# A change to a kernel

A Trainium2 kernel in Tile. Each change is traced through the code before it is run; then its result is given, and at the end why.

## The inputs

From the reference program:

~~~python
D_MODEL = 1024
BATCH = 1
SEQ = 1024
DEPTH = 2
GRID_W = 64
CTX_LEN = 256
N_MIXERS = 2
N_Q_HEADS = 16
N_KV_HEADS = 4
HEAD_DIM = 128
ATTN_WIDTH = N_Q_HEADS * HEAD_DIM
KV_WIDTH = N_KV_HEADS * HEAD_DIM
ATTN_PROJ = 2 * ATTN_WIDTH + 2 * KV_WIDTH
WINDOW = 128
BLOCK = 128
ROPE_BASE = 10000.0
CONV_WIDTH = 2 * D_MODEL
CONV_PROJ = 3 * CONV_WIDTH
CONV_K = 31
EPS = 1e-6
kernel_name = "hybrid_swa_sink_conformer_prefix_dit"
_drawn_inputs = setup_inputs
def setup_inputs(seed: int = 0) -> dict:
    key = jax.random.key(seed)
    ks = jax.random.split(key, 20)
    n_attn = (DEPTH + N_MIXERS - 1) // N_MIXERS
    n_conv = DEPTH // N_MIXERS
    nrm = jax.random.normal
    f32 = jnp.float32
    return {
        "x": nrm(ks[0], (BATCH, SEQ, D_MODEL), f32),
        "c": nrm(ks[1], (BATCH, D_MODEL), f32),
        "ctx": nrm(ks[2], (BATCH, CTX_LEN, D_MODEL), f32),
        "c_ctx": nrm(ks[3], (D_MODEL,), f32),
        "ada_w": nrm(ks[4], (DEPTH, D_MODEL, 3 * D_MODEL), f32) * D_MODEL ** -0.5,
        "ada_b": nrm(ks[5], (DEPTH, 3 * D_MODEL), f32) * 0.01,
        "norm_g": 1.0 + 0.01 * nrm(ks[6], (DEPTH, D_MODEL), f32),
        "attn_w_in": nrm(ks[7], (n_attn, D_MODEL, ATTN_PROJ), f32) * D_MODEL ** -0.5,
        "attn_sink": nrm(ks[8], (n_attn, N_Q_HEADS), f32) * 0.5,
        "attn_w_out": nrm(ks[9], (n_attn, ATTN_WIDTH, D_MODEL), f32) * ATTN_WIDTH ** -0.5,
        "conv_w_in": nrm(ks[10], (n_conv, D_MODEL, CONV_PROJ), f32) * D_MODEL ** -0.5,
        "conv_b_in": nrm(ks[11], (n_conv, CONV_PROJ), f32) * 0.01,
        "conv_dw_w": nrm(ks[12], (n_conv, CONV_K, CONV_WIDTH), f32) * CONV_K ** -0.5,
        "conv_dw_b": nrm(ks[13], (n_conv, CONV_WIDTH), f32) * 0.01,
        "conv_ln_g": 1.0 + 0.01 * nrm(ks[14], (n_conv, CONV_WIDTH), f32),
        "conv_ln_b": nrm(ks[15], (n_conv, CONV_WIDTH), f32) * 0.01,
        "conv_w_out": nrm(ks[16], (n_conv, CONV_WIDTH, D_MODEL), f32) * CONV_WIDTH ** -0.5,
        "final_g": 1.0 + 0.01 * nrm(ks[17], (D_MODEL,), f32),
    }
def setup_inputs(seed=0):
    import zlib
    import numpy as np
    out = dict(_drawn_inputs(seed))
    spreads = {}
    factors = {'ada_b': 5.506,
     'norm_g': 8.0,
     'attn_sink': 8.0,
     'conv_b_in': 54.106,
     'conv_dw_b': 64.0,
     'conv_ln_g': 64.0,
     'conv_ln_b': 64.0,
     'final_g': 31.974}
    for name, (base, spread) in spreads.items():
        noise = np.random.default_rng([zlib.crc32(name.encode()), seed]).standard_normal(out[name].shape)
        drawn = base * np.exp(spread * noise) if base else spread * noise
        out[name] = __import__('jax').numpy.asarray(drawn.astype(out[name].dtype))
    for name, factor in factors.items():
        out[name] = (out[name] * factor).astype(out[name].dtype)
    return out
~~~

## The kernel

This version passes the check below. Parts that the changes do not touch are left out, as marked.

~~~python
from contextlib import ExitStack
from collections import deque
import numpy as np
import concourse.bass as bass
import concourse.tile as tile
from concourse import mybir
from concourse._compat import with_exitstack
F32 = mybir.dt.float32
F32R = mybir.dt.float32r
AF = mybir.ActivationFunctionType
ALU = mybir.AluOpType
P = 128
D = 1024
T = 1024
CT = 256
KT = D // P
NH = 16
NG = 4
HD = 128
AW = NH * HD
KW = NG * HD
CW = 2 * D
NJ = CW // P
TAPS = 31
EPS = 1e-6
SCALE = HD ** -0.5
NEG = -1.0e30
TB = T // P
ADA_FP = ()
FILL = 12
DEFER = 6
EARLY = 2
FIRST = 5
EARLY_ROWS = 7
EARLY_FROM = 3
KEEP = 8
BYBLOCK = 3
ZV = (1, 4, 7)
P_COST = 1.5
D_COST = 0.75
JSPLIT = 15
ZFROM = 8
EA = 2
LOWS = 5
LATE_FROM = 7
LN_AT = (1, 6, 7)
LN1_AT = ((0, 2), (1, 0), (1, 1))
class Pages:
    def __init__(self, pool, n, tag, words):
        self.pool, self.tag, self.words = pool, tag, words
        self.free_ = deque(range(n))
        self.at = {}
        self.count = 0
    def alloc(self, dt, shape=None, name="pg"):
        if not self.free_:
            raise RuntimeError(str([t[1].name for t in self.at.values()]))
        i = self.free_.popleft()
        self.count += 1
        t = self.pool.tile([P] + list(shape or [self.words]), dt, tag=f"{self.tag}{i}",
                           name=f"{name}_{self.tag}_{self.count}", bufs=1)
        self.at[id(t)] = (i, t)
        return t
    def free(self, *ts):
        for t in ts:
            i, _ = self.at.pop(id(t))
            self.free_.append(i)
class InOrder:
    def __init__(self, tc, eng):
        self.tc, self.eng, self.on = tc, eng, False
    def __getattr__(self, name):
        f = getattr(self.eng, name)
        def call(*a, **k):
            r = f(*a, **k)
            return self.tc.keep_in_program_order(r) if self.on else r
        return call
# ... lines 76 to 83 left out
):
    nc = tc.nc
    V, A, G, PE, SY = (InOrder(tc, e) for e in (nc.vector, nc.scalar, nc.gpsimd, nc.tensor, nc.sync))
    def pin(which):
        for k, e in zip("VAGPS", (V, A, G, PE, SY)):
            e.on = k in which
    PSUM = bass.MemoryType.PSUM
    cpool = ctx_stack.enter_context(tc.tile_pool(name="cpool", bufs=1))
    pgpool = ctx_stack.enter_context(tc.tile_pool(name="pages", bufs=1))
    hfpool = ctx_stack.enter_context(tc.tile_pool(name="halves", bufs=1))
    ps = ctx_stack.enter_context(tc.tile_pool(name="ps", bufs=2, space=PSUM))
    dr = ctx_stack.enter_context(tc.tile_pool(name="dr", bufs=1, space=bass.MemoryType.DRAM))
    pg = Pages(pgpool, 45, "page", 1024)
    hp = Pages(hfpool, 6, "half", 528)
    uid = [0]
    def nm(s):
        uid[0] += 1
        return f"{s}_{uid[0]}"
    def ps_s():
        return ps.tile([P, 1024], F32, tag="s", name=nm("pss"), bufs=2)
    oflip = [0]
    def ps_o(i=None):
        if i is None:
            oflip[0] ^= 1
            i = oflip[0]
        return ps.tile([P, 512], F32, tag=f"o{i}", name=nm("pso"), bufs=1)
    def ps_g():
        return ps.tile([P, 512], F32, tag="g", name=nm("psg"), bufs=2)
    flip = [0]
    def ps_og():
        flip[0] ^= 1
        return ps_o() if flip[0] else ps_g()
    def ctile(shape, dt, name):
        return cpool.tile(shape, dt, tag=name, name=name, bufs=1)
    def small(shape, dt=F32, name="sm", bufs=2):
        return cpool.tile(shape, dt, tag=f"{name}", name=nm(name), bufs=bufs)
    def act(out, in_, func, **kw):
        return A.activation(out=out, in_=in_, func=func, **kw)
    def tt(eng, out, a, b, op):
        return eng.tensor_tensor(out=out, in0=a, in1=b, op=op)
    def stt(out, in0, scalar, in1, op0, op1):
        return V.scalar_tensor_tensor(out=out, in0=in0, scalar=scalar, in1=in1, op0=op0, op1=op1)
    def split_lo(eng, lo, full, hi):
        return tt(eng, lo, full, hi.bitcast(F32), ALU.subtract)
    idsel = ctile([P, P + 2], F32, "ident")
    ident, sel = idsel[:, 0:P], idsel[:, P:P + 2]
# ... lines 130 to 134 left out
    pthi = ctile([P, 22, P], F32R, "pthi")
    ptlo = ctile([P, 22, P], F32R, "ptlo")
    crow_pg = hp.alloc(F32, None, "crow")
    crow = crow_pg[0:48, 0:P]
    SY.dma_start(out=crow, in_=k_rows)
    SY.dma_start(out=idsel, in_=k_ident)
    G.memset(ones, 1.0)
    def rstd_of(ssum, n, width, part=None):
        return rstd_end(rstd_root(ssum, n, width, part), width)
    def rstd_root(ssum, n, width, part=None):
        ms = small([P, width], name=f"ms{width}")
        if part is None:
            V.tensor_scalar(out=ms, in0=ssum, scalar1=1.0 / n, scalar2=EPS, op0=ALU.mult, op1=ALU.add)
        else:
            stt(ms, ssum, 1.0 / n, part, ALU.mult, ALU.add)
        sq = small([P, width], name=f"sq{width}")
        act(sq, ms, AF.Sqrt)
        return ms, sq
    def rstd_end(roots, width):
        ms, sq = roots
        r = small([P, width], name=f"rr{width}")
        V.reciprocal(r, sq)
        q = small([P, width], name=f"rq{width}")
        stt(q, r, -0.5, r, ALU.mult, ALU.mult)
        tt(V, q, q, ms, ALU.mult)
        r2 = small([P, width], name=f"r2{width}")
        stt(r2, q, 1.5, r, ALU.add, ALU.mult)
        return r2
    def mm3(o, wh, wl, rh, rl, start, stop):
        PE.matmul(o, wh, rh, start=start, stop=False)
        PE.matmul(o, wh, rl, start=False, stop=False)
        PE.matmul(o, wl, rh, start=False, stop=stop)
    class WStream:
        def __init__(self, srcs, nraw=2, lo_eng=None, hp=False):
            self.hp = hp
            self.srcs = srcs
            self.raw, self.hl = {}, {}
            self.nl = self.ns = 0
            self.nraw = nraw
            self.lo_eng = lo_eng or (lambda i: V)
        def load(self):
            if self.nl >= len(self.srcs) or self.nl - self.ns >= self.nraw:
                return
            i = self.nl
            r = pg.alloc(F32, [KT, P], "wraw")
            SY.dma_start(out=r, in_=self.srcs[i])
            self.raw[i] = r
            self.nl += 1
        def split(self, between=None):
# ... lines 184 to 192 left out
            else:
                act(h, r, AF.Copy)
                if between:
                    between()
# ... lines 197 to 204 left out
        def need(self, i):
            while self.ns <= i:
                self.load()
                self.split()
            return self.hl[i]
        def done(self, i):
            pg.free(*self.hl.pop(i))
    def wcol(c0):
        return k_win[c0 // P]
    wk = [wcol(AW + g * P) for g in range(NG)]
    wv = [wcol(AW + KW + g * P) for g in range(NG)]
    chunks = []
    cidx = {}
    def add_chunk(key, src):
        cidx[key] = len(chunks)
        chunks.append(src)
    for key, src in (("k", 0), wk[0]), (("q", 0), wcol(0)), (("v", 0), wv[0]):
        add_chunk(key, src)
    for h in range(NH):
        add_chunk(("z", h), wcol(AW + 2 * KW + h * P))
        if h + 1 < NH:
            add_chunk(("q", h + 1), wcol((h + 1) * P))
        if h % 4 == 3 and h + 1 < NH:
            add_chunk(("k", h // 4 + 1), wk[h // 4 + 1])
            add_chunk(("v", h // 4 + 1), wv[h // 4 + 1])
    wsA = WStream(chunks, nraw=4, lo_eng=lambda i: V if i < 4 else G)
    R = {}
    araw = {}
    def ada_load(kt):
        if kt % 2 == 0:
            R[kt // 2] = hp.alloc(F32, None, "arow")
        araw[kt] = [pg.alloc(F32, [4, 256], "araw") for _ in range(2)]
        for i in range(2):
            SY.dma_start(out=araw[kt][i], in_=k_ada[kt, i])
    def load_rows(src, n):
        ts = [pg.alloc(F32, [1024], "x") for _ in range(n)]
        for i in range(n):
            SY.dma_start(out=ts[i], in_=src[i * P:(i + 1) * P, :])
        return ts
    zer_pg = hp.alloc(F32, None, "zer")
    zer_r = pg.alloc(F32R, [1024], "zerr")
    zer = zer_pg[:, 0:512]
    G.memset(zer, 0.0)
    V.tensor_copy(zer_r[:, 0:512], zer)
    idle = ps_s()[:, 0:512]
    def spin(n):
        for _ in range(n):
            PE.matmul(idle, zer_r[:, 0:P], zer_r[:, 0:512], start=True, stop=True)
    PE.on = True
# ... lines 254 to 260 left out
    for kt in range(2, 6):
        ada_load(kt)
    cs = ctile([P, 40], F32, "cs")[:, 0:16]
    tp = ps_g()
    PE.transpose(tp[:, 0:48], crow, ident[0:48, 0:48])
    act(cs, tp[:, 0:16], AF.Silu)
    V.tensor_copy(vt[:, 96:112], tp[:, 16:32])
    bcol = ctile([P, 16], F32, "bcol")
    V.tensor_copy(bcol[:, 0:8], tp[:, 32:40])
    V.tensor_scalar(out=bcol[:, 8:16], in0=tp[:, 40:48], scalar1=1.0, scalar2=None, op0=ALU.add)
    hp.free(crow_pg)
    xs1 = load_rows(x[0, 512:1024], 4)
    ada_load(6)
    ada_load(7)
    cx = load_rows(ctx[0], 2)
    vec_pg = pg.alloc(F32, [P], "vecs")
    SY.dma_start(out=vec_pg, in_=k_vecs)
    xt1 = [pg.alloc(F32, [2, 512], "xt") for _ in range(4)]
    for i in range(4):
        SY.dma_start(out=xt1[i], in_=k_xt[i])
    act(small([P, 1], name="warm", bufs=1), cs[:, 0:1], AF.Sqrt, scale=0.0)
    for t in (pthi, ptlo):
        for b in (0, 21):
            V.tensor_copy(t[:, b], zer[:, 0:P])
    c32 = pg.alloc(F32, [KT, 32], "c32")
    csv = cs.rearrange("p (r k) -> p k r", r=2)
    G.memset(c32, 0.0)
    V.tensor_copy(c32[:, :, 0:2], csv)
    hp.free(zer_pg)
    def square(t, ss, eng):
        junk = pg.alloc(F32, [1024], "junk")
        if eng is A:
            act(junk, t, AF.Square, accum_out=ss)
        else:
            V.tensor_tensor_reduce(out=junk, in0=t, in1=t, scale=1.0, scalar=0.0, op0=ALU.mult, op1=ALU.add,
                                   accum_out=ss)
        pg.free(junk)
    def sums(ts, engs):
        ss = small([P, len(ts)], name=f"ssx{len(ts)}", bufs=2)
        for i, eng in enumerate(engs):
            square(ts[i], ss[:, i:i + 1], eng)
        return ss
    def scale_rows(ts, r, engs):
        for i, eng in enumerate(engs):
            if eng is A:
                act(ts[i], ts[i], AF.Copy, scale=r[:, i:i + 1])
            else:
                eng.tensor_scalar(out=ts[i], in0=ts[i], scalar1=r[:, i:i + 1], scalar2=1.0, op0=ALU.mult, op1=ALU.mult)
# ... lines 309 to 311 left out
    def modulated(psrc, dsts, s, b, n, lo_eng, twice=False):
# ... lines 313 to 319 left out
        for dh, dl, view in dsts:
            if twice is not True:
                act(dh, view(f), AF.Copy)
            split_lo(lo_eng, dl, view(f), dh)
        pg.free(f)
    def ada_mm(kt):
        o = ps_o(0)[:, 0:256]
        for i in range(2):
            for k in range(4):
                PE.matmul(o[32 * k:32 * k + 32], c32[:, 4 * i + k, :], araw[kt][i][:, k], start=i == 0, stop=i == 1,
                          tile_position=(0, 32 * k))
        pg.free(*araw.pop(kt))
        if kt == KT - 1:
            pg.free(c32)
        return o
    def ada_row(kt):
        o = ada_mm(kt)
        V.tensor_copy(R[kt // 2][:, kt % 2 * 256:kt % 2 * 256 + 256], o)
    def ada_cols(kt):
        rw, m = R[kt // 2], mods[kt]
        cps = ps_o(1)
        for j in range(2):
            c0 = kt % 2 * 256 + j * P
            PE.matmul(cps[:, 2 * j:2 * j + 2], rw[:, c0:c0 + P], sel, start=True, stop=True)
        if kt % 2:
            hp.free(R.pop(kt // 2))
        with tc.high_priority():
            V.tensor_scalar(out=m[:, 0], in0=cps[:, 0:2], scalar1=bcol[:, kt:kt + 1], scalar2=None, op0=ALU.add)
            V.tensor_scalar(out=m[:, 1], in0=cps[:, 2:4], scalar1=bcol[:, 8 + kt:9 + kt], scalar2=vt[:, 96 + kt:97 + kt],
                            op0=ALU.add, op1=ALU.mult)
    def turn(ts, kt, bank):
        tp = bank()
        for i in range(len(ts)):
            PE.transpose(tp[:, i * P:(i + 1) * P], ts[i][:, kt * P:(kt + 1) * P], ident)
        return tp
    def turn_scaled(kt, done=0, between=None):
        tp = ps_g()
        for i in range(4):
            if between and i == 3:
                between()
            o, b = tp[:, i * P:(i + 1) * P], xs0[i][:, kt * P:(kt + 1) * P]
            if i < done:
                PE.transpose(o, b, ident)
            else:
                PE.matmul(o, b, dg[:, i], start=True, stop=True)
        return tp
    def x_tile(tp, kt, half, eng):
        Hh.append(pg.alloc(F32R, [1024], "hh"))
        Hl.append(pg.alloc(F32R, [1024], "hl"))
        sl = slice(half * 512, half * 512 + 512)
        m = mods[kt]
        with tc.high_priority():
            modulated(tp, [(Hh[kt][:, sl], Hl[kt][:, sl], lambda f: f[:, 0:512])], m[:, 1, 0:1], m[:, 0, 0:1], 512, eng, True)
    xf1 = {}
    def x_f(kt):
        xf1[kt] = f = pg.alloc(F32, [1024], "hf")
        stt(f[:, 0:512], xt1[kt // 2][:, kt % 2], mods[kt][:, 1, 0:1], rb1, ALU.mult, ALU.mult)
        if kt % 2:
            pg.free(xt1[kt // 2])
    def x_h(kt):
        act(Hh[kt][:, 512:1024], xf1[kt][:, 0:512], AF.Identity, bias=mods[kt][:, 0, 0:1])
    def x_l(kt):
        stt(Hl[kt][:, 512:1024], xf1[kt][:, 0:512], mods[kt][:, 0, 0:1], Hh[kt][:, 512:1024].bitcast(F32), ALU.add,
            ALU.subtract)
        pg.free(xf1.pop(kt))
    def c_tile(kt, bank):
        m = mods[kt]
        if kt % 4 == 0:
            Hc.append((pg.alloc(F32R, [4, CT], "hch"), pg.alloc(F32R, [4, CT], "hcl")))
        h, l = (t[:, kt % 4] for t in Hc[kt // 4])
        modulated(turn(cx, kt, bank)[:, 0:CT], [(h, l, lambda f: f[:, 0:CT])], m[:, 1, 1:2], m[:, 0, 1:2], CT, V, "A")
        if kt == KT - 1:
            pg.free(*cx)
    def x_mm(kt, half, acc, which, parts=range(3)):
        sl = slice(half * 512, half * 512 + 512)
        for n in which:
            w = wsA.hl[n]
            for p in parts:
                PE.matmul(acc[n], w[p // 2][:, kt], (Hl if p == 1 else Hh)[kt][:, sl],
                          start=kt == 0 and p == 0, stop=kt == KT - 1 and p == 2)
    def turn_vecs():
        tp = ps_o()
        PE.transpose(tp[:, 0:P], vec_pg, ident)
        V.tensor_copy(vt[:, 0:96], tp[:, 0:96])
        V.tensor_copy(abt, tp[:, 96:P])
        pg.free(vec_pg)
# ... lines 406 to 413 left out
    r0 = rstd_of(ss0, D, 4)
# ... lines 415 to 439 left out
    def second():
        scale_rows(xs0[2:4], r0[:, 2:4], (A, A))
        ada_row(2)
# ... lines 443 to 500 left out
    def vt_split(vf, n, dh, dl):
        tp = ps_o(*vbank)
        for i in range(n // P):
            PE.transpose(tp[:, i * P:(i + 1) * P], vf[:, i * P:(i + 1) * P], ident)
        t3 = tp[:, 0:n].rearrange("p (a b) -> p a b", b=P)
        act(dh, t3, AF.Copy)
        split_lo(V, dl, t3, dh)
    mask_pg = pg.alloc(F32, [1024], "mask")
    mask = mask_pg[:, 0:768]
    SY.dma_start(out=mask[:, 0:640], in_=k_mask)
    SY.dma_start(out=sink, in_=attn_sink.partition_broadcast(P).rearrange("p o h -> p (o h)"))
    V.tensor_scalar(out=nsink, in0=sink, scalar1=-1.0, scalar2=None, op0=ALU.mult)
    ozd = dr.tile([NH, P, T], F32, tag="ozd", name="ozd")
    gd = [dr.tile([1, D], F32, tag=f"gd{i}", name=f"gd{i}") for i in range(2)]
    mod1 = ctile([P, 16], F32, "mod1")
    acc_a = mask_pg[:, 768:1024]
    ada_raw = [cpool.tile([P, n], F32, tag=t, name=t + "_raw", bufs=1)[:, 0:256]
# ... lines 518 to 521 left out
    def after(ins, anchor=anchor):
        if anchor:
            tc.add_manual_dep(ins.ins, anchor[0].ins.name, mybir.DependencyInfo(
                mybir.DependencyClass.NoSync, mybir.DependencyReason.DATA), reason="behind the softmax")
# ... lines 526 to 528 left out
        def load(i):
            l, c0, kt = todo[i]
            SY.dma_start(out=ada_raw[i % 2], in_=ada_w[l, kt * P:(kt + 1) * P, c0:c0 + 256])
# ... lines 532 to 564 left out
    NK = NJ // 2
    wolA, wolC = (dr.tile([2, NK, P, 2, 512], F32, tag=n, name=n) for n in ("wolA", "wolC"))
    def pair_rows(ap, m, kk):
        return ap[kk * 256:kk * 256 + 256, m * 512:m * 512 + 512].rearrange("(a p) n -> p a n", p=P)
    made = []
    def store():
        while made:
            dst, raw = made.pop()
            SY.dma_start(out=dst, in_=raw)
            pg.free(raw)
    def low_parts():
# ... lines 576 to 578 left out
        def load(i):
            if i < len(items):
                raws[i] = pg.alloc(F32, [2, 512], "low")
                SY.dma_start(out=raws[i], in_=items[i][0])
        for i, (_, dst) in enumerate(items):
            load(i)
            raw = raws.pop(i)
            store()
            yield "open"
            for b in range(2):
                after(act(his[:, b], raw[:, b], AF.Copy), anchor_a)
                after(split_lo(G, raw[:, b], raw[:, b], his[:, b]), anchor_p)
                if b == 0:
# ... lines 592 to 599 left out
    def proj_attn():
        st, oz = {}, {}
        todo = {"load": 0, "split": 0}
        def load(i):
            s, kk = seqB[i]
            h, m = subs[s]
            w, wl = pg.alloc(F32, [2, 512], "wo"), pg.alloc(F32R, [2, 512], "wol")
            SY.dma_start(out=w, in_=pair_rows(Wo, m, kk))
            SY.dma_start(out=wl.bitcast(F32), in_=wolA[m, kk])
            st[i] = [w, wl]
            if m == 0:
                f = pg.alloc(F32, [2, 512], "ozf")
                SY.dma_start(out=f, in_=ozd[2 * kk:2 * kk + 2, :, h * 512:h * 512 + 512].rearrange("a p n -> p a n"))
                oz[(h, kk)] = f
        def split(i):
            s, kk = seqB[i]
            h, m = subs[s]
            w, wl = st[i]
            wh = pg.alloc(F32R, [2, 512], "woh")
            act(wh, w, AF.Copy)
            pg.free(w)
            st[i] = (wh, wl)
            if m == 0:
                f = oz[(h, kk)]
                oh, ol = pg.alloc(F32R, [2, 512], "ozh"), pg.alloc(F32R, [2, 512], "ozl")
                act(oh, f, AF.Copy)
                split_lo(V, ol, f, oh)
                pg.free(f)
                oz[(h, kk)] = (oh, ol)
        def ahead(i, nl, ns):
            while todo["load"] <= min(i + nl, len(seqB) - 1):
                load(todo["load"])
                todo["load"] += 1
            while todo["split"] <= min(i + ns, len(seqB) - 1):
                split(todo["split"])
                todo["split"] += 1
        def block(s, kk, b, acc, w, o):
            for e in range(2):
                lh, ll = (t[:, e, b * P:b * P + P] for t in o)
                for a, c in ((lh, w[0]), (lh, w[1]), (ll, w[0])):
                    PE.matmul(acc, a, c[:, e], start=kk == 0 and e == 0 and a is lh and c is w[0],
                              stop=kk == NK - 1 and e == 1 and a is ll)
                    yield
        for i in range(EA):
            ahead(i, 0, -1)
            yield
        ahead(0, 1, 0)
        yield
        banks = {4: ps_g(), 5: ps_g()}
        for i in range(EARLY_ROWS):
            ahead(i, EA, min(1, EARLY_ROWS - 1 - i))
            for b in range(2):
                yield from block(0, i, b, banks[4 + b], st[i], oz[(0, i)])
        yield "early"
        ta, tb = ps_s(), ps_s()
        for i in range(4):
            banks[i] = (ta, tb)[i // 2][:, i % 2 * 512:i % 2 * 512 + 512]
        held = []
        xr = None
        for i, (s, kk) in enumerate(seqB):
            h, m = subs[s]
            acc = [banks[b] for b in ((4, 5, 0, 1), (2, 3, 4, 5), (0, 1, 4, 5), (2, 0, 3, 1))[s]]
            ahead(i, EA, 0)
            if kk == 4:
                xr = [pg.alloc(F32, [2, 512], "xr") for _ in range(2)]
                for b in range(4):
                    SY.dma_start(out=xr[b // 2][:, b % 2],
                                 in_=x[0, (4 * h + b) * P:(4 * h + b + 1) * P, m * 512:m * 512 + 512])
            w, o = st.pop(i), oz[(h, kk)]
            if i >= len(seqB) - BYBLOCK:
                ahead(i, EA, 1)
                held.append((kk, w, o))
                bgA(s, kk)
# ... lines 673 to 679 left out
                continue
            for b in range(2 if i < EARLY_ROWS else 0, 4):
                run(block(s, kk, b, acc[b], w, o))
                if b == 2:
                    ahead(i, EA, 1)
            pg.free(*w)
            if m:
                pg.free(*oz.pop((h, kk)))
            bgA(s, kk)
            if kk == NK - 1:
# ... lines 690 to 692 left out
    def evac0(s, b, acc, xr):
        h, m = subs[s]
        ns = slice(m * 512, m * 512 + 512)
        rows = slice((4 * h + b) * P, (4 * h + b + 1) * P)
        if b % 2 == 0:
            x1[(m, b // 2)] = pg.alloc(F32, [2, 512], "x1")
        if m == 0:
            x1[b] = small([P, 2], name="ssf", bufs=8)
        t, ss = x1[(m, b // 2)][:, b % 2], x1[b]
        tt(V, t, acc, gbc0[0][:, ns], ALU.mult)
        tt(G if b % 2 and s < len(subs) - 1 else V, t, t, xr[b // 2][:, b % 2], ALU.add)
        if b % 2:
            pg.free(xr[b // 2])
        SY.dma_start(out=x1d[rows, ns], in_=t)
# ... lines 707 to 724 left out
    def turn_in(h, kt):
        if kt % 2 == 0:
            for t, name in ((H2h, "h2h"), (H2l, "h2l")):
                h2pg[h].append(pg.alloc(F32R, [2, 2, 256], name))
                for a in range(2):
                    t[(h, kt + a)] = h2pg[h][-1][:, a]
        tp = ps_o()
        for b in range(4):
            PE.transpose(tp[:, b * P:(b + 1) * P],
                         x1[("n", kt // 4, b // 2)][:, b % 2, kt % 4 * P:kt % 4 * P + P], ident)
        with tc.high_priority():
            modulated(tp, [(H2h[(h, kt)], H2l[(h, kt)], lambda f: f[:, 0:512].rearrange("p (n a) -> p a n", a=2))],
# ... lines 737 to 739 left out
    x1d = dr.tile([T, D], F32, tag="x1d", name="x1d")
# ... lines 741 to 743 left out
    def early_proj():
        pg.free(*Hh, *Hl, cos, sin)
        for v in projA:
            if v == "early":
                break
            yield
    kvt = {}
    qt = {}
    zt = {}
    def gemm_half(wc, half, o):
        wh, wl = wc
        sl = slice(half * 512, half * 512 + 512)
        for kt in range(KT):
            PE.matmul(o, wh[:, kt], Hh[kt][:, sl], start=kt == 0, stop=False)
            yield
            PE.matmul(o, wh[:, kt], Hl[kt][:, sl], start=False, stop=False)
            yield
            PE.matmul(o, wl[:, kt], Hh[kt][:, sl], start=False, stop=kt == KT - 1)
            yield
    def rope(o, sl, d, ropes=None, hold=None):
        qe, qs = (hp.alloc(F32, None, "rope") for _ in range(2))
        m = (hp if ropes is None else pg).alloc(F32, None, "rope")
# ... lines 766 to 772 left out
        def add(behind=None):
            i = tt(G if ropes is None and hold is None else V, r, r, w, ALU.add)
            if behind:
                after(i, [behind])
            act(d[0][:, sl], r, AF.Copy)
        def low():
            split_lo(G if ropes is None else V, d[1][:, sl], r, d[0][:, sl])
            hp.free(qe, qs)
            (hp if ropes is None else pg).free(m)
        def rest(behind):
            add(behind)
            low()
# ... lines 785 to 794 left out
    def finish(kind, n, half, o, d, ropes=None, hold=None):
        sl = slice(half * 512, half * 512 + 512)
# ... lines 797 to 813 left out
        def tail():
            if half == 2:
                vt_split(f, CT, *(c[:, i].rearrange("p (a b) -> p a b", b=P) for i in (2, 3)))
            else:
                vt_split(f, 512, *(t[:, half * 4:half * 4 + 4] for t in d))
            hp.free(f)
        return tail
    def target(kind, n):
        if kind == "q":
            qt[n] = d = (pg.alloc(F32R, [1024], "qh"), pg.alloc(F32R, [1024], "ql"))
        elif kind == "k":
            kvt[n] = [pg.alloc(F32R, [1024], "kh"), pg.alloc(F32R, [1024], "kl"), pg.alloc(F32R, [4, CT], "kvc")]
            d = kvt[n][0:2]
        elif kind == "v":
            kvt[n] += [pg.alloc(F32R, [TB, P], "vh"), pg.alloc(F32R, [TB, P], "vl")]
            d = kvt[n][3:5]
        else:
            zt[n] = d = pg.alloc(F32, [1024], "zs")
        return d
    def gemm_ctx(wc, o):
        for kt in range(KT):
            h, l = (t[:, kt % 4] for t in Hc[kt // 4])
            for a, b in ((0, h), (0, l), (1, h)):
                PE.matmul(o[:, 0:CT], wc[a][:, kt], b, start=kt == 0 and a == 0 and b is h, stop=kt == KT - 1 and a == 1)
                yield
    PARTS = {"q": (0, 1), "z": (0, 1), "k": (0, 1, 2), "v": (2, 0, 1)}
    def job(key):
        kind, n = key
        i = cidx[key]
        wc = wsA.need(i)
        d = target(kind, n)
        wsA.load()
        late = None
        hold = [] if kind == "k" else None
        for half in PARTS[kind]:
            o = ps_g()
            gh = gemm_ctx(wc, o) if half == 2 else gemm_half(wc, half, o)
            for m, _ in enumerate(gh):
                yield
                if m == DEFER - 1 and late:
                    late()
            if half == PARTS[kind][0] and wsA.ns <= i + 1:
                wsA.split()
                wsA.load()
            late = finish(kind, n, half, o, d, hold=hold)
        if late:
            vlate[n] = late
        wsA.done(i)
        if key == ("v", NG - 1):
            for t in Hc:
                pg.free(*t)
    def run(gen):
        for _ in gen:
            pass
    fillq = deque()
    finished = set()
    def fill(n, until=None):
        while n > 0 and fillq and until not in finished:
            try:
                next(fillq[0][1])
                n -= 1
            except StopIteration:
                finished.add(fillq.popleft()[0])
    def enqueue(key):
        fillq.append((key, job(key)))
    ptile = {}
    def scores(h, qb):
        g = h // 4
        q = qt[h]
        kk = kvt[g]
        c = kk[2]
        k0, k1 = max(qb - 1, 0), min(qb + 1, TB - 1)
        nw = (k1 - k0 + 1) * P
        s = ps_s()
        w0 = 512 - nw
        qsl = slice(qb * P, qb * P + P)
        ksl = slice(k0 * P, k0 * P + nw)
        for n, (a, b) in enumerate(((0, 0), (0, 1), (1, 0))):
            PE.matmul(s[:, w0:512], q[a][:, qsl], kk[b][:, ksl], start=n == 0, stop=n == 2)
            PE.matmul(s[:, 512:768], q[a][:, qsl], c[:, b], start=n == 0, stop=n == 2)
        p = pg.alloc(F32, [1024], "p")
        sc8 = small([P, 3], name="sc", bufs=6)
        nmx, l0, ri = (sc8[:, i:i + 1] for i in range(3))
        w = nw + CT
        act(p[:, w:w + 1], nsink[:, h:h + 1], AF.Copy)
        sc = dict(scale=-SCALE, scalar=nsink[:, h:h + 1], op0=ALU.add, op1=ALU.min, accum_out=nmx)
        if qb == TB - 1:
            V.tensor_tensor_reduce(
                out=p[:, 0:w].rearrange("p (a b) -> p a b", a=2),
                in0=s[:, w0:768].rearrange("p (a b) -> p a b", a=2),
                in1=mask.rearrange("p (a b) -> p a b", a=2)[:, :, 0:256],
                **sc)
        else:
            V.tensor_tensor_reduce(out=p[:, 0:w], in0=s[:, w0:768], in1=mask[:, 640 - w:640], **sc)
        act(p[:, 0:w + 1], p[:, 0:w + 1], AF.Exp, bias=nmx, scale=-1.0, accum_out=l0)
        V.reciprocal(ri, l0)
        anchor_p[:] = [G.tensor_scalar(out=p[:, 0:w], in0=p[:, 0:w], scalar1=ri, scalar2=1.0, op0=ALU.mult, op1=ALU.mult)]
        ptile[(h, qb)] = p
    def transposes(h, qb):
        p = ptile.pop((h, qb))
        k0, k1 = max(qb - 1, 0), min(qb + 1, TB - 1)
        nb = k1 - k0 + 1
        tb = ps_s()
        ql = qb % 4
        rels = []
        for kb in range(k1, k0 - 1, -1):
            rel = 1 - (kb - qb)
            rels.append(rel)
            PE.transpose(tb[:, rel * P:(rel + 1) * P], p[:, (kb - k0) * P:(kb - k0 + 1) * P], ident)
        for i in range(2):
            PE.transpose(tb[:, (3 + i) * P:(4 + i) * P], p[:, (nb + i) * P:(nb + i + 1) * P], ident)
        pg.free(p)
        tv = tb[:, 0:640].rearrange("p (a b) -> p a b", b=P)
        for r0, r1 in (((0, 2), (3, 5)) if qb == 0 else ((1, 5),) if qb == TB - 1 else ((0, 5),)):
            b0 = 1 + ql + 4 * r0
            bs = slice(b0, b0 + 4 * (r1 - r0 - 1) + 1, 4)
            anchor_a[:] = [act(pthi[:, bs], tv[:, r0:r1], AF.Copy)]
            anchor[:] = [split_lo(V, ptlo[:, bs], tv[:, r0:r1], pthi[:, bs])]
    def pv(h, half):
        g = h // 4
        c, vh, vl = kvt[g][2:5]
        o = ps_o(0)
        q0 = half * 4
        work = [(*(c[:, n, i * P:i * P + P] for n in (2, 3)), slice(13 + 4 * i, 17 + 4 * i), slice(0, 512)) for i in range(2)]
        for kb in range(max(q0 - 1, 0), min(q0 + 4, TB - 1) + 1):
            qa, qz = max(kb - 1, q0), min(kb + 1, q0 + 3)
            b0 = 1 + 4 * (1 - (kb - qa)) + (qa - q0)
            n = qz - qa + 1
            if n == 1 and kb > qa:
                work.append((vh[:, kb], vl[:, kb], slice(0, 5, 4), slice(256, 512)))
            elif n == 1:
                work.append((vh[:, kb], vl[:, kb], slice(9, 22, 12), slice(0, 256)))
            else:
                work.append((vh[:, kb], vl[:, kb], slice(b0, b0 + 5 * (n - 1) + 1, 5),
                             slice((qa - q0) * P, (qz - q0 + 1) * P)))
        for n, (a, b, ps_, os_) in enumerate(work):
            last = n == len(work) - 1
            PE.matmul(o[:, os_], a, pthi[:, ps_], start=n == 0, stop=False)
            PE.matmul(o[:, os_], a, ptlo[:, ps_], start=False, stop=False)
            PE.matmul(o[:, os_], b, pthi[:, ps_], start=False, stop=last)
        sl = slice(half * 512, half * 512 + 512)
        oz = hp.alloc(F32, None, "oz")
        stt(oz[:, 0:512], o, 0.5, zt[h][:, sl], ALU.mult, ALU.mult)
        SY.dma_start(out=ozd[h, :, sl], in_=oz[:, 0:512])
        hp.free(oz)
        if half:
            pg.free(zt.pop(h))
            pg.free(*qt.pop(h))
    d0 = [target("k", 0), [], []]
    tails = []
    ropes0 = deque()
    def finished0(half, acc, which=range(3), ropes=None):
        for n in which:
            t = finish("kqv"[n], 0, half, acc[n], d0[n], ropes)
            if t:
                tails.append(t)
    def ctx0(kind, n, bank=ps_g):
        o = bank()
        for _ in gemm_ctx(wsA.hl[n], o):
            pass
        t = finish(kind, 0, 2, o, d0[n])
        if t:
            tails.append(t)
    finished0(0, acc0, (2,), ropes0)
    x_h(1)
    x_l(1)
    x_f(2)
    scale_rows(cx, rc, (A, A))
    sa = ps_s()
    acc1 = [sa[:, 0:512], sa[:, 512:1024], ps_g()]
    for kt in range(KT):
# ... lines 985 to 996 left out
        if 0 < kt < 5:
            for _ in range(2):
                b = (KT - len(ctodo)) % 3
                c_tile(ctodo.popleft(), lambda: ps_o(b) if b < 2 else ps_g())
        if kt == 5:
            for i in (1, 2):
                d0[i].extend(target("kqv"[i], 0))
            wsA.load()
        if kt >= 6 and tails:
            tails.pop(0)()
        if kt == 6:
            wsA.split()
            ctx0("k", 0)
        if kt == 7:
            ctx0("v", 2, lambda: ps_o(1))
        if kt == KT - 1:
            scores(0, 0)
# ... lines 1014 to 1019 left out
    while len(tails) > 1:
        tails.pop(0)()
    steps = [(h, qb) for h in range(NH) for qb in range(TB)]
    lows = low_parts()
    lstate = ["shut"]
    pvq = deque()
    vbank.append(0)
    enqueue(("z", 0))
    enqueue(("q", 1))
    fill(18)
    while tails:
        tails.pop()()
    for _ in range(2):
        next(adag)
    for i, (h, qb) in enumerate(steps):
        if qb == 0:
            for n in (() if h % 4 == 3 else (h + 1,) if h % 4 or not h else (h, h + 1)):
                enqueue(("z", n))
                if n + 1 < NH:
                    enqueue(("q", n + 1))
        if (h, qb) == (NH - 1, EARLY_FROM - 2):
            run(lows)
        if h == NH - 1 and EARLY_FROM - 2 <= qb < EARLY_FROM:
            next(projA)
        if (h, qb) == (NH - 1, EARLY_FROM):
            next(projA)
            fillq.append((("wo", 0), early_proj()))
        nxt = steps[i + 1] if i + 1 < len(steps) else None
        regroup = nxt and nxt[1] == 0 and nxt[0] % 4 == 0
        if nxt and nxt[1] == 0:
            fill(1000, ("q", h + 1))
        if nxt and not regroup:
            scores(*nxt)
        if not regroup:
            fill(15 if h and h % 4 == 0 and qb < 4 else FILL)
        if pvq:
            pv(*pvq.popleft())
        if regroup:
            g = nxt[0] // 4
            old = kvt[g - 1]
            run(job(("k", g)))
            transposes(h, qb)
            run(job(("v", g)))
            pv(h, 1)
            pg.free(*old)
            scores(*nxt)
            vlate.pop(g)()
            continue
        transposes(h, qb)
        if lstate[0] == "open" or h and (h % 4 < 3 or qb < LOWS):
            lstate[0] = next(lows, "shut")
        else:
            store()
        if qb % 4 == 3:
            pvq.append((h, qb // 4))
        for _ in range(2 if qb == 1 or qb == 6 and h % 2 else 1):
            if next(adag, None):
                break
    while pvq:
        fill(12)
        pv(*pvq.popleft())
    fill(1000)
    pg.free(*kvt[NG - 1])
    pg.free(mask_pg)
    def gate_rows(i):
        t = pg.alloc(F32, [1024], "gate")
        SY.dma_start(out=t, in_=gd[i].partition_broadcast(P).rearrange("p o d -> p (o d)"))
        return t
    for _ in adag:
        pass
    stt(mod1[:, 8:16], mod1[:, 8:16], 1.0, vt[:, 104:112], ALU.add, ALU.mult)
    gbc0.append(gate_rows(0))
    dwr = pg.alloc(F32, [1024], "dwr"), pg.alloc(F32, [1024], "dwr")
    for i in range(2):
        G.memset(dwr[i][0:32, :], 0.0)
        SY.dma_start(out=dwr[i][0:TAPS, :], in_=conv_dw_w[0, :, i * 1024:(i + 1) * 1024])
    def turn_taps(q):
        o = ps_o()
        for i in range(4):
            j = q * 4 + i
            PE.transpose(o[:, i * 32:(i + 1) * 32], dwr[j // 8][0:32, (j % 8) * P:(j % 8 + 1) * P], ident[0:32, 0:32])
        V.tensor_copy(dww[:, q * 4:q * 4 + 4, :], o[:, 0:128].rearrange("p (a b) -> p a b", b=32)[:, :, 0:TAPS])
        if q == 3:
            pg.free(*dwr)
            sum_taps()
    for q in range(4):
        later.append(lambda q=q: turn_taps(q))
# ... lines 1107 to 1117 left out
    zsd = dr.tile([NJ, P, T], F32, tag="zsd", name="zsd")
    ubuf, usbuf = [], []
    for t in ("pthi", "ptlo"):
        f = cpool.tile([P, 5, 528], F32, tag=t, name=nm("ubuf"), bufs=1)
# ... lines 1122 to 1127 left out
    def sum_taps():
        V.tensor_copy(wsum[:, :, 0:1], dww[:, :, 0:1])
        tt(V, wsum[:, :, 1:16], dww[:, :, 2:31:2], dww[:, :, 1:30:2], ALU.add)
    dwb2 = ctile([P, NJ], F32, "dwb2")
    V.tensor_scalar(out=dwb2, in0=vt[:, 48:64], scalar1=2.0, scalar2=None, op0=ALU.mult)
# ... lines 1133 to 1137 left out
    def v2(ap):
        return ap.rearrange("p (a b) -> p a b", b=256)
    def conv_dve(j, n0, n1):
        u, st = ubuf[j % 4], conv[(j, n0)]
        n = n1 - n0
        if n0 == 256:
            acc = ps_o(0)
            e, sm = acc[:, 0:n], acc[:, 256:256 + n]
        else:
# ... lines 1147 to 1153 left out
        def chain(ins):
            nonlocal last
            if last is not None:
                tc.add_manual_dep(ins.ins, last.ins.name, mybir.DependencyInfo(
                    mybir.DependencyClass.NoSync, mybir.DependencyReason.DATA), reason="interleave")
            last = ins
        for i in range(16):
# ... lines 1161 to 1164 left out
            else:
                chain(stt(e, ui, w, e, ALU.mult, ALU.add))
            yield
            w = wsum[:, j, i:i + 1]
# ... lines 1169 to 1214 left out
    def conv_unit(j, n0, n1, whole=None):
        if (j, n0) not in conv:
            st = {"done": False, "us": None, "n0": n0, "n1": whole or n1}
            conv[(j, n0)] = st
            if whole and whole > n1:
                conv[(j, n1)] = st
            pq.append(conv_pool(j, n0, whole or n1))
        opened.add((j, n0))
        dq.append(conv_dve(j, n0, n1))
    rot = [0]
    budget = {"d": 0.0, "p": 0.0}
    def pump(q, key, dt, cost):
        budget[key] = min(budget[key] + dt, 30.0)
        while q and budget[key] >= cost:
            try:
                next(q[0])
                budget[key] -= cost
            except StopIteration:
                q.popleft()
    def advance(dt):
        pump(pq, "p", dt, P_COST)
        pump(dq, "d", dt, D_COST)
    def vh(j, half):
        return vpg[j][:, :, half * 256:half * 256 + 256]
    def layer_norm(half):
# ... lines 1240 to 1258 left out
        qa = hp.alloc(F32, None, "qa")
# ... lines 1260 to 1290 left out
    def late_seq():
        yield from layer_norm(0)
        for j in range(JSPLIT, NJ):
            conv_unit(j, 256, 512)
        while dq or pq:
            advance(2.6)
            yield 2.6
        yield from layer_norm(1)
# ... lines 1299 to 1329 left out
        sl = slice(half * 512, half * 512 + 512)
# ... lines 1331 to 1367 left out
        def __missing__(self, key):
            return sigp[:, key[1]]
# ... lines 1370 to 1386 left out
    def tok_rows(ap, h, b):
        n0 = h * 256 + b % 2 * P
        return ap.rearrange("(n a) d -> a n d", a=2)[b // 2, n0:n0 + P]
    def w_load(i):
        s, kk = seqB[i]
        m = subs[s][1]
        w, wl = pg.alloc(F32, [2, 512], "wo"), pg.alloc(F32R, [2, 512], "wol")
        SY.dma_start(out=w, in_=pair_rows(Wp, m, kk))
        SY.dma_start(out=wl.bitcast(F32), in_=wolC[m, kk])
        wst[i] = [w, wl]
    def w_split(i):
        w, wl = wst[i]
        wh = pg.alloc(F32R, [2, 512], "woh")
        act(wh, w, AF.Copy)
        pg.free(w)
        wst[i] = (wh, wl)
    def g_split(s, k):
        h, m = subs[s]
        if (h, k) not in gst:
            t = pg.alloc(F32R, [2, 2, 256], "gs")
            act(t[:, 0], vh(k, h), AF.Copy)
            split_lo(V, t[:, 1], vh(k, h), t[:, 0])
            gst[(h, k)] = t
            vdone(k, h)
    def vdone(k, h):
        if h:
            pg.free(vpg.pop(k))
# ... lines 1414 to 1422 left out
        SY.dma_start(out=xr, in_=tok_rows(x1d, h, b)[:, ns])
# ... lines 1424 to 1449 left out
        SY.dma_start(out=xr, in_=tok_rows(x1d, 1, 3)[:, 512:1024])
        part = [x2[3][:, 0:1], None, None]
# ... lines 1452 to 1467 left out
        act(t0, t0, AF.Copy, scale=r)
        SY.dma_start(out=dst[:, 0:512], in_=t0)
        stt(t1, t1, r, fg[:, 512:1024], ALU.mult, ALU.mult)
        SY.dma_start(out=dst[:, 512:1024], in_=t1)
    used = []
    def bgB(s, kk):
        ln_run(14.0, (s, kk) in LN1_AT)
    def proj_out():
        todo = {"load": 0, "split": 0, "g": 0}
        def ahead(i, nl, ns, ng):
            while todo["load"] <= min(i + nl, len(seqB) - 1):
                w_load(todo["load"])
                todo["load"] += 1
            while todo["split"] <= min(i + ns, len(seqB) - 1):
                w_split(todo["split"])
                todo["split"] += 1
            while todo["g"] <= min(i + ng, len(seqB) - 1):
                s, kk = seqB[todo["g"]]
                for e in range(2):
                    g_split(s, 2 * kk + e)
                todo["g"] += 1
# ... lines 1489 to 1492 left out
        ta, tb = ps_s(), ps_s()
        banks = [ta[:, 0:512], ta[:, 512:1024], tb[:, 0:512], tb[:, 512:1024], ps_g(), ps_g()]
        held = []
        for i, (s, kk) in enumerate(seqB):
# ... lines 1497 to 1502 left out
            gh = [gst[(h, 2 * kk + e)] for e in range(2)]
            def block(b, cols=slice(0, 512), o=None, first=False, kk=kk, wh=wh, wl=wl, gh=gh, acc=acc):
                bs = slice(b % 2 * P, b % 2 * P + P)
                o = acc[b] if o is None else o
                for e in range(2):
                    lh, ll = gh[e][:, 0, b // 2, bs], gh[e][:, 1, b // 2, bs]
                    PE.matmul(o, lh, wh[:, e, cols], start=(kk == 0 or first) and e == 0, stop=False)
                    PE.matmul(o, lh, wl[:, e, cols], start=False, stop=False)
                    PE.matmul(o, ll, wh[:, e, cols], start=False, stop=kk == NK - 1 and e == 1)
# ... lines 1512 to 1542 left out
    def bgA(s, kk):
        if s == 2 and kk == 6:
            wsB.load()
            wsB.load()
        if s == 3 and kk >= 5:
            wsB.split()
        for _ in range(2 if kk >= 2 else 0):
            if later:
                later.popleft()()
# ... lines 1552 to 1581 left out
    SY.dma_start(out=fg, in_=final_g.partition_broadcast(P))
# ... lines 1583 to 1588 left out
    grid_w, base, half = 64, 10000.0, HD // 2
# ... lines 1590 to 1606 left out
def _columns(w):
    return w.reshape(KT, P, -1, P).transpose(2, 1, 0, 3)
def _laid_out(i):
    rows = [i["c"], i["c_ctx"], i["norm_g"], i["ada_b"][0, 0:2 * D]]
    vecs = [i["conv_b_in"], i["conv_dw_b"], i["conv_ln_g"], i["conv_ln_b"], i["ada_b"][0, 2 * D:], i["ada_b"][1]]
    ada = i["ada_w"][0, :, 0:2 * D].reshape(2, 4, P, 2, KT, P).transpose(4, 0, 2, 1, 3, 5).reshape(KT, 2, P, 4, 2 * P)
    return {"k_rows": np.concatenate([v.reshape(-1, P) for v in rows]),
            "k_vecs": np.concatenate([v.reshape(-1, P) for v in vecs]),
            "k_ada": ada, "k_win": _columns(i["attn_w_in"][0]), "k_wconv": _columns(i["conv_w_in"][0]),
            "k_xt": i["x"][0, 512:].reshape(512, 4, 2, P).transpose(1, 3, 2, 0)}
_INS = ["x", "ctx", "ada_w", "attn_sink", "attn_w_out", "conv_dw_w", "conv_w_out", "final_g"]
_OUTS = [((1, T, D), "float32")]
def kernel(**inputs):
# ... lines 1620 to 1625 left out
    for name, a in named:
        arrays[f"in_{name}_dram"] = np.ascontiguousarray(a)
        args.append(nc.dram_tensor(f"in_{name}_dram", a.shape, mybir.dt.from_np(a.dtype), kind="ExternalInput").ap())
    for i, (shape, dtype) in enumerate(_OUTS):
        dt = mybir.dt.from_np(np.dtype(dtype))
        args.append(nc.dram_tensor(f"out_{i}_dram", shape, dt, kind="ExternalOutput").ap())
# ... lines 1632 to 1636 left out
~~~

## The check

Each version is built for the chip and then run in the instruction-level simulator with its race detector on. The run must end, and the outputs must be finite and agree with the reference within bounds. A version can fail by a data race, a semaphore race, a deadlock, NaN or inf, wrong values, a read of memory that it has not written, or a refusal by the build. The simulator fills memory that was never written with NaN and refuses most reads of bytes that still belong to an earlier tile. Tile gives a tile its slot at its first write; tiles of one tag take their slots in the order in which the code first writes them, while other ready work may be reordered; a deadlock over slots is found when the kernel is built. The race detector takes semaphore waits and drains, with what follows from them, as order. Queue order serves between TensorE's matmuls and transposes, except in the row-tile case below; on another engine it does not order a compute instruction's write after an earlier compute instruction's read, whatever the distance. It also counts as data races, when nothing orders them, two engines on one PSUM bank and 32-partition quadrant, reads included; two matmuls from different row tiles of one tiling mode into one bank and quadrant; and two Pool instructions in which different Q7 cores both read or both write the same 16 partitions, the cores being counted from each operand's start partition. A wait on an engine's compute instruction covers its earlier compute instructions. Most reads of SBUF or PSUM bytes last written under another tensor's name are refused, padding included.

## Change 1, to the kernel above

~~~diff
--- before.py
+++ after.py
@@ -279,9 +279,6 @@
     for i in range(4):
         SY.dma_start(out=xt1[i], in_=k_xt[i])
     act(small([P, 1], name="warm", bufs=1), cs[:, 0:1], AF.Sqrt, scale=0.0)
-    for t in (pthi, ptlo):
-        for b in (0, 21):
-            V.tensor_copy(t[:, b], zer[:, 0:P])
     c32 = pg.alloc(F32, [KT, 32], "c32")
     csv = cs.rearrange("p (r k) -> p k r", r=2)
     G.memset(c32, 0.0)
@@ -647,7 +644,7 @@
         yield
         banks = {4: ps_g(), 5: ps_g()}
         for i in range(EARLY_ROWS):
-            ahead(i, EA, min(1, EARLY_ROWS - 1 - i))
+            ahead(i, min(EA, EARLY_ROWS - 1 - i), min(1, EARLY_ROWS - 1 - i))
             for b in range(2):
                 yield from block(0, i, b, banks[4 + b], st[i], oz[(0, i)])
         yield "early"
@@ -909,56 +906,84 @@
         V.reciprocal(ri, l0)
         anchor_p[:] = [G.tensor_scalar(out=p[:, 0:w], in0=p[:, 0:w], scalar1=ri, scalar2=1.0, op0=ALU.mult, op1=ALU.mult)]
         ptile[(h, qb)] = p
+        if qb == TB - 1:
+            pg.free(*qt.pop(h))
     def transposes(h, qb):
         p = ptile.pop((h, qb))
         k0, k1 = max(qb - 1, 0), min(qb + 1, TB - 1)
         nb = k1 - k0 + 1
         tb = ps_s()
         ql = qb % 4
-        rels = []
         for kb in range(k1, k0 - 1, -1):
-            rel = 1 - (kb - qb)
-            rels.append(rel)
-            PE.transpose(tb[:, rel * P:(rel + 1) * P], p[:, (kb - k0) * P:(kb - k0 + 1) * P], ident)
+            at = 2 - 2 * (kb - qb)
+            PE.transpose(tb[:, at * P:(at + 1) * P], p[:, (kb - k0) * P:(kb - k0 + 1) * P], ident)
         for i in range(2):
-            PE.transpose(tb[:, (3 + i) * P:(4 + i) * P], p[:, (nb + i) * P:(nb + i + 1) * P], ident)
+            at = 1 + 2 * i
+            PE.transpose(tb[:, at * P:(at + 1) * P], p[:, (nb + i) * P:(nb + i + 1) * P], ident)
         pg.free(p)
         tv = tb[:, 0:640].rearrange("p (a b) -> p a b", b=P)
-        for r0, r1 in (((0, 2), (3, 5)) if qb == 0 else ((1, 5),) if qb == TB - 1 else ((0, 5),)):
-            b0 = 1 + ql + 4 * r0
-            bs = slice(b0, b0 + 4 * (r1 - r0 - 1) + 1, 4)
+        a0, a1 = int(qb == TB - 1), 4 if qb == 0 else 5
+        runs = [(a0, a1, slice(ql + 4 * a0, ql + 4 * a1 - 3, 4))]
+        if h % 2 == 0 and qb == 3:
+            runs = [(1, 5, slice(7, 20, 4)), (0, 1, slice(20, 21))]
+        elif h % 2 == 0 and qb == 4:
+            runs = [(0, 4, slice(0, 13, 4)), (4, 5, slice(21, 22))]
+        for r0, r1, bs in runs:
             anchor_a[:] = [act(pthi[:, bs], tv[:, r0:r1], AF.Copy)]
+        for r0, r1, bs in runs:
             anchor[:] = [split_lo(V, ptlo[:, bs], tv[:, r0:r1], pthi[:, bs])]
-    def pv(h, half):
-        g = h // 4
-        c, vh, vl = kvt[g][2:5]
-        o = ps_o(0)
-        q0 = half * 4
-        work = [(*(c[:, n, i * P:i * P + P] for n in (2, 3)), slice(13 + 4 * i, 17 + 4 * i), slice(0, 512)) for i in range(2)]
-        for kb in range(max(q0 - 1, 0), min(q0 + 4, TB - 1) + 1):
-            qa, qz = max(kb - 1, q0), min(kb + 1, q0 + 3)
-            b0 = 1 + 4 * (1 - (kb - qa)) + (qa - q0)
-            n = qz - qa + 1
-            if n == 1 and kb > qa:
-                work.append((vh[:, kb], vl[:, kb], slice(0, 5, 4), slice(256, 512)))
-            elif n == 1:
-                work.append((vh[:, kb], vl[:, kb], slice(9, 22, 12), slice(0, 256)))
-            else:
-                work.append((vh[:, kb], vl[:, kb], slice(b0, b0 + 5 * (n - 1) + 1, 5),
-                             slice((qa - q0) * P, (qz - q0 + 1) * P)))
+    shared = []
+    def pv_mm(o, work):
         for n, (a, b, ps_, os_) in enumerate(work):
             last = n == len(work) - 1
             PE.matmul(o[:, os_], a, pthi[:, ps_], start=n == 0, stop=False)
             PE.matmul(o[:, os_], a, ptlo[:, ps_], start=False, stop=False)
             PE.matmul(o[:, os_], b, pthi[:, ps_], start=False, stop=last)
+    def pv(h, half):
+        if half == 2:
+            return pv_shared(h)
+        c, vh, vl = kvt[h // 4][2:5]
+        o = ps_o(0)
+        q0 = half * 4
+        work = [(*(c[:, n, i * P:i * P + P] for n in (2, 3)), slice(4 + 8 * i, 8 + 8 * i), slice(0, 512)) for i in range(2)]
+        for kb in range(q0, q0 + 4):
+            qa, qz = max(kb - 1, q0), min(kb + 1, q0 + 3)
+            b0 = qa - q0 + 8 * (qa - kb + 1)
+            work.append((vh[:, kb], vl[:, kb], slice(b0, b0 + 9 * (qz - qa) + 1, 9), slice((qa - q0) * P, (qz - q0 + 1) * P)))
+        pv_mm(o, work)
         sl = slice(half * 512, half * 512 + 512)
+        if h % 2 == 0 and half == 0:
+            shared[:] = [pg.alloc(F32, [1024], "ozs")]
+        part = shared[0]
         oz = hp.alloc(F32, None, "oz")
-        stt(oz[:, 0:512], o, 0.5, zt[h][:, sl], ALU.mult, ALU.mult)
-        SY.dma_start(out=ozd[h, :, sl], in_=oz[:, 0:512])
+        own, edge = (slice(128, 512), slice(0, 128)) if half else (slice(0, 384), slice(384, 512))
+        zv = zt[h][:, sl]
+        e0 = 256 * half + 128 * (1 - h % 2)
+        stt(part[:, e0:e0 + 128], o[:, edge], 0.5, zv[:, edge], ALU.mult, ALU.mult)
+        stt(oz[:, own], o[:, own], 0.5, zv[:, own], ALU.mult, ALU.mult)
+        SY.dma_start(out=ozd[h, :, sl][:, own], in_=oz[:, own])
         hp.free(oz)
         if half:
+            act(part[:, 768 - 256 * (h % 2):1024 - 256 * (h % 2)], zt[h][:, 384:640], AF.Copy)
             pg.free(zt.pop(h))
-            pg.free(*qt.pop(h))
+    def pv_shared(h):
+        vh, vl = kvt[h // 4][3:5]
+        o = ps_o(0)
+        pv_mm(o[:, 0:256], [(vh[:, 4], vl[:, 4], slice(3, 21, 17), slice(0, 256))])
+        pv_mm(o[:, 256:512], [(vh[:, 3], vl[:, 3], slice(16, 22, 5), slice(0, 256))])
+        part = shared.pop()
+        oz = hp.alloc(F32, None, "oz")
+        ov, sv, pv_ = (t[:, 0:512].rearrange("p (q e n) -> p e q n", q=2, e=2) for t in (o, oz, part))
+        zv = part[:, 512:1024].rearrange("p (e q n) -> p e q n", q=2, e=2)
+        for e in range(2):
+            stt(sv[:, e], ov[:, e], 0.5, zv[:, e], ALU.mult, ALU.mult)
+        tt(V, oz[:, 0:512], oz[:, 0:512], part[:, 0:512], ALU.add)
+        for e in range(2):
+            SY.dma_start(out=ozd[h - e, :, 384:640].rearrange("p (q n) -> p q n", q=2), in_=sv[:, e])
+        hp.free(oz)
+        pg.free(part)
+        if h % 4 == 3:
+            pg.free(vh, vl)
     d0 = [target("k", 0), [], []]
     tails = []
     ropes0 = deque()
@@ -1061,7 +1086,7 @@
             transposes(h, qb)
             run(job(("v", g)))
             pv(h, 1)
-            pg.free(*old)
+            pg.free(*old[:3])
             scores(*nxt)
             vlate.pop(g)()
             continue
@@ -1072,14 +1097,17 @@
             store()
         if qb % 4 == 3:
             pvq.append((h, qb // 4))
+        if qb == 1 and h and h % 2 == 0:
+            pvq.append((h - 1, 2))
         for _ in range(2 if qb == 1 or qb == 6 and h % 2 else 1):
             if next(adag, None):
                 break
     while pvq:
         fill(12)
         pv(*pvq.popleft())
+    pv(NH - 1, 2)
     fill(1000)
-    pg.free(*kvt[NG - 1])
+    pg.free(*kvt[NG - 1][:3])
     pg.free(mask_pg)
     def gate_rows(i):
         t = pg.alloc(F32, [1024], "gate")
~~~

### Trace

1. Hunks in order.
- Setup: the `tensor_copy` zeroing of slots 0 and 21 of `pthi`/`ptlo` goes.
- `proj_attn`: early load distance becomes `min(EA, EARLY_ROWS - 1 - i)`.
- `scores`: `qt[h]` is freed after qb 7.
- `transposes`: a new block order in `tb` (tag s) and new slots of the 22.
- `pv`: only in-half key blocks; edge columns go to a page `ozs` through `shared`.
- `pv_shared`: tag o0, a half page, and DMAs to `ozd` columns 384:640 of two heads.
- Main loop: `old[:3]`, `pvq.append((h - 1, 2))`, a final `pv(NH - 1, 2)`, `kvt[NG - 1][:3]`.

2. Layout in `tb`. `at = 2 - 2 * (kb - qb)` puts the next key at 0, the diagonal at 2 and the previous key at 4; context goes to 1 and 3. For qb 0, blocks 0..3 are written and the run is 0..4 exclusive. For qb 7, a0 = 1, and 1..4 are written and read. In the middle all five are. No unwritten PSUM column is read.

3. Slots. The ordinary run is `slice(ql + 4 * a0, ql + 4 * a1 - 3, 4)`. With qb 1 it is 1,5,9,13,17; with qb 7 it is 7,11,15,19, four slots for four blocks; with qb 0 it is 0,4,8,12. Even head, qb 3: 7,11,15,19 plus 20. Even head, qb 4: 0,4,8,12 plus 21. Thus next = ql, ctx0 = 4+ql, diagonal = 8+ql, ctx1 = 12+ql, previous = 16+ql. All counts match.

4. Reads in `pv`. Context is 4:8 and 12:16. kb = q0: qa = q0, b0 = 8, slots 8,17. kb = q0+1: b0 = 0, slots 0,9,18. kb = q0+2: 1,10,19. kb = q0+3: 2,11, and `slice(2, 12, 9)` gives two. Each is the correct (query, key) pair. Omitted are only query 3 with key 4 and query 4 with key 3.

5. Were the removed zeros needed? They filled slots 0 and 21, which the old strided pairs read. Now slot 0 is written at qb 0 and qb 4 of every head before its `pv`, and 21 at qb 4 of an even head before the odd partner's shared product. Slot 19 for half 0 of an even head comes from the four-block run. No read meets an unwritten slot. `zer` is still alive at `c32` and is freed afterwards.

6. `pv_shared(h)`, h odd. Key 4: `slice(3, 21, 17)` is 3 and 20, odd then even. Key 3: `slice(16, 22, 5)` is 16 and 21, odd then even. The four column blocks are (q, e), e = 0 odd. That agrees with `"p (q e n) -> p e q n"`.

7. Do slots 3, 16, 20, 21 survive? Take h = 1. Slot 3 is written at (1,3); (1,7) skips a = 0. Slot 16 is written at (1,4); (2,0) has a1 = 4 and skips it. (2,1) writes 1,5,9,13,17. `pvq.append((1, 2))` at (2,1) is popped at (2,2), before `transposes(2, 2)`. Slot 20 is rewritten only at (2,3). For h = 3, regroup calls `pv(3, 1)` directly and the shared product follows at (4,2). For h = 15 the explicit call follows the drained queue. The last reads precede the overwrites in code, and Tile makes the waits.

8. `has_written`. Within `pv_mm` the first matmul has start=True. In `pv` it covers all 512 columns, so the later ones add. In `pv_shared` the second group's start clears the bits of the whole bank. Does this hurt columns 0:256? The Trainium skill's PSUM page says only bits are cleared, not data; the first group has already issued its three matmuls and TensorE's PSUM writes land in issue order. Its sum stays.

9. Gate algebra. Even half 0 goes to `e0 = 128`, odd to 0, half 1 adds 256: the (q, e) order. z goes to 768:1024 for even and 512:768 for odd heads; `zv` reads (e, q, n) from 512, so e = 0 is odd. Columns 384:640 are queries 3 and 4. The result is 0.5·o·z plus 0.5·extra·z, linear, hence equal. `part` is fully written: four edge blocks and two z blocks.

10. Life of `shared`: replaced at `pv(even, 0)`, step (e,4); popped at step (e+2,2). For h = 2: popped at (2,2), allocated at (2,4). No clash, and the final pop finds head 14's page.

11. Operands. `stt` reads `ov` from PSUM and `zv` from SBUF: one PSUM tensor input. `tt` has two SBUF inputs starting at partition 0. The DMAs step only free columns and keep partition outermost. `sv[:, e]` is [128,2,128], equal to the rearranged destination.

12. `ozd` coverage per head: 0:384, 384:640, 640:1024. Whole.

13. Early loads. Row kk needs heads 2kk and 2kk+1, half 0, up to column 512. At i = 6 the distance is 0, so the last row is 6, heads 12 and 13; `pv(13, 2)` is emitted at (14,2), before (15,1). Would the old distance have read head 15 early? Row 7 now loads only in the main part, after `pv(NH - 1, 2)`. Splits reach i+1, which is always loaded. The definition of `seqB` is not printed, but `block(0, i, ..., oz[(0, i)])` fixes row i as kk = i.

14. Frees. `qt[h]` is last read in `scores(h, 7)`, emitted just before the free; `pv` no longer frees it. `old[:3]` is kh, kl, kvc; `pv(3, 1)` has read kvc. `vh`, `vl` go at heads 3, 7, 11, 15, once each. For head 15 that precedes `kvt[NG - 1][:3]`. No double free. Every tile's accesses precede its page's next allocation in code, so no slot cycle arises.

15. Does the pool of 45 pages run out? Against the old code: +1 for `ozs` in most steps, -2 for q from (h,6) to (h+1,0), +2 for old v from regroup to (4g,2). Earlier peaks lie at the fill of (h+1,0), before `pv` released q and z, and in the regroup, which held ten k/v pages plus q and z; both now hold one page fewer. At (4,0)..(4,2) there are three more pages than before, but z(5), q(5) and the rest of old k are absent, about level with the steady peak. In steps 4 and 5 the net is one more, where only one z exists. `WStream.split` and `low_parts` are partly unprinted, so the total cannot be formed. This remains the residual risk. At the end, the shorter early distance saves about five pages.

16. Half pages: `pv_shared` takes one, as `pv` does, at a point where only z/q jobs are pending; `finish` is unprinted.

17. PSUM contention: `act` and `split_lo` both read `tb`; both loops stay within one tile, whose same-bank pairs Tile serialises. `ps_o(0)` rotates one slot, with each use completed in code before the next.

18. Weighing: layout, slot lives, order and algebra all close. The riskiest new access is the deferred read of slots 3/16/20/21, closed by a1 = 4 at qb 0, a0 = 1 at qb 7, and the pop at (h,2). The forecast is a pass, with page exhaustion at build as the remaining doubt.

Verdict before the run: it passes the check (chance of passing: 85 in 100).

### Result

The version passed the check.

## Why change 1 passed

A near version produced NaN or inf:

~~~text
NonfiniteError: ozd_598 has 32768 nan elements, 25%
~~~

From that version to this one:

~~~diff
--- before.py
+++ after.py
@@ -645,5 +645,5 @@
         banks = {4: ps_g(), 5: ps_g()}
         for i in range(EARLY_ROWS):
-            ahead(i, EA, min(1, EARLY_ROWS - 1 - i))
+            ahead(i, min(EA, EARLY_ROWS - 1 - i), min(1, EARLY_ROWS - 1 - i))
             for b in range(2):
                 yield from block(0, i, b, banks[4 + b], st[i], oz[(0, i)])
@@ -941,7 +941,7 @@
             PE.matmul(o[:, os_], b, pthi[:, ps_], start=False, stop=last)
     def pv(h, half):
+        if half == 2:
+            return pv_shared(h)
         c, vh, vl = kvt[h // 4][2:5]
-        if half == 2:
-            return pv_shared(h, vh, vl)
         o = ps_o(0)
         q0 = half * 4
@@ -967,5 +967,6 @@
             act(part[:, 768 - 256 * (h % 2):1024 - 256 * (h % 2)], zt[h][:, 384:640], AF.Copy)
             pg.free(zt.pop(h))
-    def pv_shared(h, vh, vl):
+    def pv_shared(h):
+        vh, vl = kvt[h // 4][3:5]
         o = ps_o(0)
         pv_mm(o[:, 0:256], [(vh[:, 4], vl[:, 4], slice(3, 21, 17), slice(0, 256))])
@@ -982,4 +983,6 @@
         hp.free(oz)
         pg.free(part)
+        if h % 4 == 3:
+            pg.free(vh, vl)
     d0 = [target("k", 0), [], []]
     tails = []
@@ -1084,6 +1087,5 @@
             run(job(("v", g)))
             pv(h, 1)
-            pv(h, 2)
-            pg.free(*old)
+            pg.free(*old[:3])
             scores(*nxt)
             vlate.pop(g)()
@@ -1096,5 +1098,5 @@
         if qb % 4 == 3:
             pvq.append((h, qb // 4))
-        if qb == 1 and h % 4 == 2:
+        if qb == 1 and h and h % 2 == 0:
             pvq.append((h - 1, 2))
         for _ in range(2 if qb == 1 or qb == 6 and h % 2 else 1):
@@ -1106,5 +1108,5 @@
     pv(NH - 1, 2)
     fill(1000)
-    pg.free(*kvt[NG - 1])
+    pg.free(*kvt[NG - 1][:3])
     pg.free(mask_pg)
     def gate_rows(i):
~~~

The riskiest place is the early read of `ozd`. The change defers columns 384:640 of each head pair to `pv_shared`; for heads 14 and 15 that is `pv(NH - 1, 2)`, after the loop. `proj_attn` rows are already being loaded by then.

Row kk loads `ozd[2 * kk:2 * kk + 2, :, 0:512]`. With distance `EA` = 2, `ahead(5, ...)` loads row 7, heads 14 and 15. Five fills of 12 from (15,3) to (15,7) cover rows 0 to 4, so row 5 starts in the `fill(12)` under `while pvq:`, before `pv(NH - 1, 2)`. Columns 384:512 are then unwritten: 2·128·128 = 32768 of 2·128·512 = 131072 elements, 25%, exactly the message. The load precedes the write in code, so no dependency makes it wait.

`min(EA, EARLY_ROWS - 1 - i)` stops early loads at row 6, whose last writer, `pv(13, 2)`, comes at (14,2). Row 7 loads after the final shared product. The kernel before the change also used `EA`, but its `pv(15, 0)`, popped at (15,4), wrote all of columns 0:512.

The deciding rule comes from the code: a load must stand after every writer whose values it needs. The near version's load would take stale DRAM on a chip too; not run.

The trace in hindsight. The forecast was right. Step 13 decided it: it asked whether the old distance read head 15 early and closed it with row 6 as the last early row; it did not count the fills that place row 7's load before `pv(NH - 1, 2)`. Steps 3, 4, 6 and 7 recount correctly. Step 16 is false in "only z/q jobs are pending": at `pv(NH - 1, 2)` job z of head 15 has finished and the queue holds `("wo", 0)`. The pass settles the page doubt of step 15 and the half-page doubt of step 16, both of which rested on left-out lines. Step 13 also took row order from an unprinted `seqB`; the 25% agrees with it.

To carry over. When part of a buffer's write is deferred, find every prefetch of that buffer, work out by loop counts where its load is emitted, and check that it comes after the last deferred write of the bytes it reads, even where that is the final one outside the loop.
